# Moving some weight-block sums to accumulating DMAs, batching the dt row and local sums, and sending every SSD group through DRAM

A Trainium2 kernel in Tile, reviewed for correctness before it was run.

## The reference

~~~python
import math
import jax, jax.numpy as jnp
from jax import lax
import numpy as np
D_MODEL = 1024
BATCH = 1
SEQ = 256
DEPTH = 1
DEC_BATCH = 1
DEC_SEQ = 256
PAST_LEN = 128
GRID_W = 64
NA_HEADS = 16
NA_HEAD_DIM = 64
NA_WIDTH = NA_HEADS * NA_HEAD_DIM
WIN_R = 8
WIN_C = 16
QCB = WIN_C
KCB = 2 * WIN_C
NCB = GRID_W // QCB
SSD_EXPAND = 2
D_INNER = SSD_EXPAND * D_MODEL
SSD_HEAD_DIM = 64
SSD_HEADS = D_INNER // SSD_HEAD_DIM
SSD_GROUPS = 8
SSD_STATE = 128
SSD_CONV = 5
SSD_CHUNK = 128
CONV_CH = D_INNER + 2 * SSD_GROUPS * SSD_STATE
MEM_TOKENS = 256
MEM_HEADS = 4
MEM_HEAD_DIM = 256
MEM_WIDTH = MEM_HEADS * MEM_HEAD_DIM
N_BRANCH = 3
D_FF = 2816
IN_SIZES = (NA_WIDTH, NA_WIDTH, NA_WIDTH, MEM_WIDTH, D_INNER, CONV_CH, 2 * SSD_HEADS, N_BRANCH * D_MODEL)
IN_WIDTH = 3 * NA_WIDTH + MEM_WIDTH + D_INNER + CONV_CH + 2 * SSD_HEADS + N_BRANCH * D_MODEL
RMS_EPS = 1e-6
NEG_INF = -1e30
kernel_name = 'hybrid_na_ssd_memory_encoder'
def split_sizes(x, sizes):
    idx = [int(i) for i in np.cumsum(sizes)[:-1]]
    return jnp.split(x, idx, axis=-1)
def rms_norm(x, g):
    xf = x.astype(jnp.float32)
    y = xf * lax.rsqrt(jnp.mean(xf * xf, axis=-1, keepdims=True) + RMS_EPS)
    return (y * g.astype(jnp.float32)).astype(x.dtype)
def grouped_rms_norm(x, g, groups):
    shp = x.shape
    xg = x.reshape(shp[:-1] + (groups, shp[-1] // groups))
    return rms_norm(xg, g.reshape(groups, shp[-1] // groups)).reshape(shp)
def swiglu(x, w_gate, w_up, w_down):
    return (jax.nn.silu(x @ w_gate) * (x @ w_up)) @ w_down
def depthwise_conv(x, w, b):
    y = lax.conv_general_dilated(x, w[:, None, :], window_strides=(1,),
                                 padding=[(SSD_CONV // 2, SSD_CONV // 2)],
                                 dimension_numbers=('NWC', 'WIO', 'NWC'),
                                 feature_group_count=x.shape[-1])
    return y + b
def neighborhood_attention(q, k, v, rpb):
    bsz, t, h, dh = q.shape
    rows = t // GRID_W
    kr = min(WIN_R, rows)
    q = q.reshape(bsz, rows, GRID_W, h, dh)
    k = k.reshape(bsz, rows, GRID_W, h, dh)
    v = v.reshape(bsz, rows, GRID_W, h, dh)
    key_c0 = np.clip(np.arange(NCB) * QCB - WIN_C // 2, 0, GRID_W - KCB)
    kcol = key_c0[:, None] + np.arange(KCB)[None, :]
    qcol = np.arange(NCB)[:, None] * QCB + np.arange(QCB)[None, :]
    col_start = np.clip(qcol - WIN_C // 2, 0, GRID_W - WIN_C)
    kc = kcol[:, None, :]
    col_valid = (kc >= col_start[..., None]) & (kc < col_start[..., None] + WIN_C)
    rel_col = np.clip(kc - qcol[..., None] + WIN_C - 1, 0, 2 * WIN_C - 2)
    rpb_col = rpb.astype(jnp.float32)[:, :, rel_col]
    valid = jnp.asarray(col_valid)[None, None, :, :, None, :]
    scale = dh ** -0.5
    def row_block(r):
        rs = jnp.clip(r - kr // 2, 0, rows - kr)
        q_r = lax.dynamic_index_in_dim(q, r, axis=1, keepdims=False).reshape(bsz, NCB, QCB, h, dh)
        k_b = lax.dynamic_slice_in_dim(k, rs, kr, axis=1)[:, :, kcol]
        v_b = lax.dynamic_slice_in_dim(v, rs, kr, axis=1)[:, :, kcol]
        s = jnp.einsum('bnqhd,brnkhd->bhnqrk', q_r, k_b, preferred_element_type=jnp.float32) * scale
        rel_row = rs + jnp.arange(kr) - r + (WIN_R - 1)
        bias = jnp.transpose(rpb_col[:, rel_row], (0, 2, 3, 1, 4))
        s = jnp.where(valid, s + bias[None], NEG_INF)
        p = jax.nn.softmax(s.reshape(s.shape[:4] + (kr * KCB,)), axis=-1).reshape(s.shape)
        o = jnp.einsum('bhnqrk,brnkhd->bnqhd', p.astype(v.dtype), v_b)
        return o.reshape(bsz, GRID_W, h, dh)
    out = lax.map(row_block, jnp.arange(rows))
    return jnp.transpose(out, (1, 0, 2, 3, 4)).reshape(bsz, t, h * dh)
def ssd_chunked(x, dt, a, bm, cm):
    x = x.astype(jnp.float32)
    dt = dt.astype(jnp.float32)
    bm = bm.astype(jnp.float32)
    cm = cm.astype(jnp.float32)
    bsz, t, h, p = x.shape
    g, n = bm.shape[2], bm.shape[3]
    r = h // g
    l = SSD_CHUNK
    nc = t // l
    xc = (x * dt[..., None]).reshape(bsz, nc, l, g, r, p)
    bc = bm.reshape(bsz, nc, l, g, n)
    cc = cm.reshape(bsz, nc, l, g, n)
    a_cum = jnp.cumsum((dt * a).reshape(bsz, nc, l, g, r), axis=2)
    seg = a_cum[:, :, :, None] - a_cum[:, :, None, :]
    lower = jnp.asarray(np.tril(np.ones((l, l), dtype=bool)))[:, :, None, None]
    decay = jnp.exp(jnp.where(lower, seg, -jnp.inf))
    cb = jnp.einsum('bclgn,bcsgn->bclsg', cc, bc)
    y_diag = jnp.einsum('bclsgr,bcsgrp->bclgrp', cb[..., None] * decay, xc)
    decay_s = jnp.exp(a_cum[:, :, -1:] - a_cum)
    states = jnp.einsum('bclgn,bclgrp->bcgrpn', bc, xc * decay_s[..., None])
    chunk_decay = jnp.exp(a_cum[:, :, -1])
    def step(hs, inp):
        s, d = inp
        return hs * d[..., None, None] + s, hs
    h0 = jnp.zeros((bsz, g, r, p, n), jnp.float32)
    _, prev = lax.scan(step, h0, (jnp.moveaxis(states, 1, 0), jnp.moveaxis(chunk_decay, 1, 0)))
    prev = jnp.moveaxis(prev, 0, 1)
    y_off = jnp.einsum('bclgn,bcgrpn->bclgrp', cc, prev) * jnp.exp(a_cum)[..., None]
    return (y_diag + y_off).reshape(bsz, t, h, p)
def memory_attention(q, k, v):
    bsz, t, h, dh = q.shape
    s = jnp.einsum('bthd,bmhd->bhtm', q, k, preferred_element_type=jnp.float32) * dh ** -0.5
    pr = jax.nn.softmax(s, axis=-1).astype(v.dtype)
    return jnp.einsum('bhtm,bmhd->bthd', pr, v).reshape(bsz, t, h * dh)
def encoder_layer(x, mem, ffn1_norm, ffn1_w_gate, ffn1_w_up, ffn1_w_down, mix_norm, w_in,
                  na_q_norm, na_k_norm, na_rpb, conv_w, conv_b, dt_bias_f, dt_bias_b,
                  a_log_f, a_log_b, ssd_d, ssd_norm, mem_norm, w_mem_kv, mem_q_norm, mem_k_norm,
                  w_br_na, w_br_ssd, w_br_mem, w_out, ffn2_norm, ffn2_w_gate, ffn2_w_up, ffn2_w_down):
    bsz, t, _ = x.shape
    x = x + 0.5 * swiglu(rms_norm(x, ffn1_norm), ffn1_w_gate, ffn1_w_up, ffn1_w_down)
    u = rms_norm(x, mix_norm)
    proj = u @ w_in
    q_na, k_na, v_na, q_mem, z, xbc, dt_raw, gate_logits = split_sizes(proj, IN_SIZES)
    q_na = rms_norm(q_na.reshape(bsz, t, NA_HEADS, NA_HEAD_DIM), na_q_norm)
    k_na = rms_norm(k_na.reshape(bsz, t, NA_HEADS, NA_HEAD_DIM), na_k_norm)
    v_na = v_na.reshape(bsz, t, NA_HEADS, NA_HEAD_DIM)
    o_na = neighborhood_attention(q_na, k_na, v_na, na_rpb)
    xbc = jax.nn.silu(depthwise_conv(xbc, conv_w, conv_b))
    xs, bm, cm = split_sizes(xbc, (D_INNER, SSD_GROUPS * SSD_STATE, SSD_GROUPS * SSD_STATE))
    xs = xs.reshape(bsz, t, SSD_HEADS, SSD_HEAD_DIM)
    bm = bm.reshape(bsz, t, SSD_GROUPS, SSD_STATE)
    cm = cm.reshape(bsz, t, SSD_GROUPS, SSD_STATE)
    dt_f, dt_b = split_sizes(dt_raw.astype(jnp.float32), (SSD_HEADS, SSD_HEADS))
    dt_f = jax.nn.softplus(dt_f + dt_bias_f.astype(jnp.float32))
    dt_b = jax.nn.softplus(dt_b + dt_bias_b.astype(jnp.float32))
    a_f = -jnp.exp(a_log_f.astype(jnp.float32))
    a_b = -jnp.exp(a_log_b.astype(jnp.float32))
    y_fwd = ssd_chunked(xs, dt_f, a_f, bm, cm)
    y_bwd = jnp.flip(ssd_chunked(jnp.flip(xs, 1), jnp.flip(dt_b, 1), a_b, jnp.flip(bm, 1), jnp.flip(cm, 1)), 1)
    y_ssd = y_fwd + y_bwd + ssd_d.astype(jnp.float32)[:, None] * xs.astype(jnp.float32)
    y_ssd = y_ssd.reshape(bsz, t, D_INNER).astype(x.dtype) * jax.nn.silu(z)
    o_ssd = grouped_rms_norm(y_ssd, ssd_norm, SSD_GROUPS)
    kv_m = rms_norm(mem, mem_norm) @ w_mem_kv
    k_m, v_m = split_sizes(kv_m, (MEM_WIDTH, MEM_WIDTH))
    m = mem.shape[1]
    q_m = rms_norm(q_mem.reshape(bsz, t, MEM_HEADS, MEM_HEAD_DIM), mem_q_norm)
    k_m = rms_norm(k_m.reshape(bsz, m, MEM_HEADS, MEM_HEAD_DIM), mem_k_norm)
    v_m = v_m.reshape(bsz, m, MEM_HEADS, MEM_HEAD_DIM)
    o_mem = memory_attention(q_m, k_m, v_m)
    g_na, g_ssd, g_mem = split_sizes(jax.nn.sigmoid(gate_logits), (D_MODEL, D_MODEL, D_MODEL))
    merged = g_na * (o_na @ w_br_na) + g_ssd * (o_ssd @ w_br_ssd) + g_mem * (o_mem @ w_br_mem)
    x = x + merged @ w_out
    x = x + 0.5 * swiglu(rms_norm(x, ffn2_norm), ffn2_w_gate, ffn2_w_up, ffn2_w_down)
    return x
def setup_inputs(seed: int = 0) -> dict:
    key = jax.random.key(seed)
    ks = iter(jax.random.split(key, 64))
    def nrm(shape, scale):
        return scale * jax.random.normal(next(ks), shape, jnp.float32)
    def gain(n):
        return 1.0 + nrm((DEPTH, n), 0.02)
    def dt_bias():
        dt = jnp.exp(jax.random.uniform(next(ks), (DEPTH, SSD_HEADS), jnp.float32,
                                        minval=math.log(1e-3), maxval=math.log(1e-1)))
        return dt + jnp.log(-jnp.expm1(-dt))
    def a_log():
        return jnp.log(jax.random.uniform(next(ks), (DEPTH, SSD_HEADS), jnp.float32, minval=1.0, maxval=16.0))
    return {
        'x_prompt': nrm((BATCH, SEQ, D_MODEL), 1.0),
        'x_sample': nrm((DEC_BATCH, DEC_SEQ, D_MODEL), 1.0),
        'mem_prompt': nrm((BATCH, MEM_TOKENS, D_MODEL), 1.0),
        'mem_sample': nrm((DEC_BATCH, MEM_TOKENS, D_MODEL), 1.0),
        'ffn1_norm': gain(D_MODEL),
        'ffn1_w_gate': nrm((DEPTH, D_MODEL, D_FF), D_MODEL ** -0.5),
        'ffn1_w_up': nrm((DEPTH, D_MODEL, D_FF), D_MODEL ** -0.5),
        'ffn1_w_down': nrm((DEPTH, D_FF, D_MODEL), D_FF ** -0.5),
        'mix_norm': gain(D_MODEL),
        'w_in': nrm((DEPTH, D_MODEL, IN_WIDTH), D_MODEL ** -0.5),
        'na_q_norm': gain(NA_HEAD_DIM),
        'na_k_norm': gain(NA_HEAD_DIM),
        'na_rpb': nrm((DEPTH, NA_HEADS, 2 * WIN_R - 1, 2 * WIN_C - 1), 0.02),
        'conv_w': nrm((DEPTH, SSD_CONV, CONV_CH), SSD_CONV ** -0.5),
        'conv_b': nrm((DEPTH, CONV_CH), 0.02),
        'dt_bias_f': dt_bias(),
        'dt_bias_b': dt_bias(),
        'a_log_f': a_log(),
        'a_log_b': a_log(),
        'ssd_d': 1.0 + nrm((DEPTH, SSD_HEADS), 0.02),
        'ssd_norm': gain(D_INNER),
        'mem_norm': gain(D_MODEL),
        'w_mem_kv': nrm((DEPTH, D_MODEL, 2 * MEM_WIDTH), D_MODEL ** -0.5),
        'mem_q_norm': gain(MEM_HEAD_DIM),
        'mem_k_norm': gain(MEM_HEAD_DIM),
        'w_br_na': nrm((DEPTH, NA_WIDTH, D_MODEL), NA_WIDTH ** -0.5),
        'w_br_ssd': nrm((DEPTH, D_INNER, D_MODEL), D_INNER ** -0.5),
        'w_br_mem': nrm((DEPTH, MEM_WIDTH, D_MODEL), MEM_WIDTH ** -0.5),
        'w_out': nrm((DEPTH, D_MODEL, D_MODEL), D_MODEL ** -0.5),
        'ffn2_norm': gain(D_MODEL),
        'ffn2_w_gate': nrm((DEPTH, D_MODEL, D_FF), D_MODEL ** -0.5),
        'ffn2_w_up': nrm((DEPTH, D_MODEL, D_FF), D_MODEL ** -0.5),
        'ffn2_w_down': nrm((DEPTH, D_FF, D_MODEL), D_FF ** -0.5),
    }
def reference(x_prompt, x_sample, mem_prompt, mem_sample, ffn1_norm, ffn1_w_gate, ffn1_w_up,
              ffn1_w_down, mix_norm, w_in, na_q_norm, na_k_norm, na_rpb, conv_w, conv_b,
              dt_bias_f, dt_bias_b, a_log_f, a_log_b, ssd_d, ssd_norm, mem_norm, w_mem_kv,
              mem_q_norm, mem_k_norm, w_br_na, w_br_ssd, w_br_mem, w_out, ffn2_norm,
              ffn2_w_gate, ffn2_w_up, ffn2_w_down):
    layer_weights = (ffn1_norm, ffn1_w_gate, ffn1_w_up, ffn1_w_down, mix_norm, w_in,
                     na_q_norm, na_k_norm, na_rpb, conv_w, conv_b, dt_bias_f, dt_bias_b,
                     a_log_f, a_log_b, ssd_d, ssd_norm, mem_norm, w_mem_kv, mem_q_norm,
                     mem_k_norm, w_br_na, w_br_ssd, w_br_mem, w_out, ffn2_norm, ffn2_w_gate,
                     ffn2_w_up, ffn2_w_down)
    y_prompt = x_prompt
    y_sample = x_sample
    for l in range(DEPTH):
        w_l = [w[l] for w in layer_weights]
        y_prompt = encoder_layer(y_prompt, mem_prompt, *w_l)
        y_sample = encoder_layer(y_sample, mem_sample, *w_l)
    return (y_prompt, y_sample)
_first_inputs = setup_inputs
def setup_inputs(seed=0):
    import zlib
    import numpy as np
    out = dict(_first_inputs(seed))
    spreads = {}
    factors = {'ffn1_norm': 5.9,
     'mix_norm': 3.958,
     'na_q_norm': 8.0,
     'na_k_norm': 8.0,
     'na_rpb': 8.0,
     'conv_b': 3.852,
     'ssd_d': 8.0,
     'ssd_norm': 6.093,
     'mem_norm': 8.0,
     'mem_q_norm': 8.0,
     'mem_k_norm': 8.0,
     'ffn2_norm': 8.0}
    for name, (base, spread) in spreads.items():
        noise = np.random.default_rng([zlib.crc32(name.encode()), seed]).standard_normal(out[name].shape)
        drawn = base * np.exp(spread * noise) if base else spread * noise
        out[name] = __import__('jax').numpy.asarray(drawn.astype(out[name].dtype))
    for name, factor in factors.items():
        out[name] = (out[name] * factor).astype(out[name].dtype)
    return out
_narrow_inputs = setup_inputs
def setup_inputs(seed=0):
    out = dict(_narrow_inputs(seed))
    wider = {'na_rpb': 12.0, 'conv_b': 7.59, 'ssd_d': 12.0, 'ssd_norm': 8.77}
    for name, times in wider.items():
        mean = out[name].mean()
        out[name] = (mean + times * (out[name] - mean)).astype(out[name].dtype)
    return out
_drawn_inputs = setup_inputs
def setup_inputs(seed=0):
    import zlib
    import numpy as np
    out = dict(_drawn_inputs(seed))
    spreads = {}
    factors = {'ssd_d': 29.61}
    for name, (base, spread) in spreads.items():
        noise = np.random.default_rng([zlib.crc32(name.encode()), seed]).standard_normal(out[name].shape)
        drawn = base * np.exp(spread * noise) if base else spread * noise
        out[name] = __import__('jax').numpy.asarray(drawn.astype(out[name].dtype))
    for name, factor in factors.items():
        out[name] = (out[name] * factor).astype(out[name].dtype)
    return out
~~~

## The kernel before

This version passed the check below.

Parts that the change does not touch are left out, as marked.

~~~python
from collections import deque
import numpy as np
import concourse.bass as bass
from concourse import mybir
F32 = mybir.dt.float32
F32R = mybir.dt.float32r
I32 = mybir.dt.int32
AF = mybir.ActivationFunctionType
ALU = mybir.AluOpType
AX = mybir.AxisListType
PSUM = bass.MemoryType.PSUM
D = 1024
NT = 512
KD = 8
DFF = 2816
CBLOCKS = ((0, 512), (512, 512), (1024, 512), (1536, 512), (2048, 512), (2560, 256))
RING, DEPTH, WARM = 9, 8, 13
PRODUCTS = (1, 2, 5, 6, 3, 7, 4)
BANKS = {1: "A", 2: "D", 5: "C", 6: "A", 3: "C", 7: "A", 4: "A"}
EPS = 1e-6
MAGIC = float(0x5F3759DF)
NEG = -1e30
KEY0 = (0, 8, 24, 32)
STRIP0 = (16, 8, 8, 0)
COL_V, COL_QM, COL_Z, COL_X, COL_B, COL_C, COL_DT, COL_G = (
    2048, 3072, 4096, 6144, 8192, 9216, 10240, 10304)
class Item:
    def __init__(self, src, nk, m, loads, sums=()):
        self.src, self.nk, self.m, self.loads, self.sums = src, nk, m, list(loads), list(sums)
ITEMS = []
def add_item(*args, **kw):
    ITEMS.append(Item(*args, **kw))
    return len(ITEMS) - 1
def plain(mat, k0, nk, col, m):
    n = f"c{len(ITEMS)}"
    return add_item(n, nk, m, [(n, (mat, k0, nk, col, m))])
def seven(kind, p, key, block, nh):
    out = []
    for h in range(nh):
        n = lambda b: f"{kind}{key}.{h}.{b}"
        blk = lambda b: block(int(b[1]) - 1, int(b[2]) - 1, h)
        loads, src, sums = {1: (["B11"], "B11", []), 2: (["B21"], "B21", []), 5: (["B12"], "B11", [("B11", "B12")]),
                            6: (["B22"], "B11", [("B11", "B22")]), 3: ([], "B22", []), 7: ([], "B12", [("B12", "B22")]),
                            4: (["B21."], "B11", [("B11", "B21.")])}[p]
        _, _, nk, _, m = blk("B11")
        it = add_item(n(src), nk, m, [(n(b), blk(b)) for b in loads], [tuple(n(b) for b in t) for t in sums])
        out.append((kind, (*key, p, h, nh), [it]))
    return out
def make_plan():
    s = []
    def a(kind, key, mat, col, ks=((0, 8),), m=128):
        s.append((kind, key, [plain(mat, k0, nk, col, m) for k0, nk in ks]))
    def quad(kind, q, mat, col):
        for c in range(4):
            s.append((kind, (q, c), [plain(mat, 2 * c, 2, col, 512)]))
    def ffn(f):
        before = None
        for ci, (c0, w) in enumerate(CBLOCKS + ((DFF, 0),)):
            n, down = w // 256, list(range(4)) if before else []
            def next_down():
                if down:
                    mp = down.pop(0)
                    s.append(("d", (f, ci - 1, mp), [plain(f + "_w_down", before[0], before[1], 256 * mp, 256)]))
            def part(p, ci=ci, c0=c0, w=w, n=n):
                s.extend(seven("gu", p, (f, ci), lambda i, j, h: (f + ("_w_up", "_w_gate")[j], 4 * i + 4 // n * h, 4 // n, c0, w), n))
            if f == "ffn1" and ci == 0:
                for j, mat in enumerate(("_w_up", "_w_gate")):
                    for c in range(4):
                        n = 1 if j == c == 0 else 2
                        s.append(("pl", (f, j, c), [plain(f + mat, 2 * c + i, n, c0, w) for i in range(0, 2, n)]))
            else:
                for p in PRODUCTS if w else ():
                    if p == 4 and ci == 0:
                        rest = part
                        continue
                    part(p)
                    if p == 1 and ci == 1 and f == "ffn2":
                        rest(4)
                    if p in ((5, 6, 3, 7) if n == 2 else (5, 3, 7, 4)):
# ... lines 80 to 91 left out
    quad("vm", 1, "w_mem_kv", 1536)
    a("dt", 0, "w_in", COL_DT, m=64)
    sets = [("qm", 0, COL_QM, COL_QM + 512), ("v", 0, COL_V, COL_V + 512), ("qk", 0, 0, 1024), ("qk", 1, 512, 1536)]
    def sv(i, p):
        kind, c, *cols = sets[i]
        s.extend(seven("sv", p, (kind, c), lambda i, j, h: ("w_in", 4 * i + 2 * h, 2, cols[j], 512), 2))
    for i in range(4):
        for p in PRODUCTS[:-1]:
            sv(i, p)
            if p == 1 and i:
                sv(i - 1, 4)
    for j in range(8):
        gate("mem", j)
        if j == 0:
            sv(3, 4)
        if j > 1:
            branch("mem", j - 2)
# ... lines 109 to 111 left out
    for g in range(8):
        for i, (ct, col) in enumerate(((16 + g, COL_B + 128 * g), (24 + g, COL_C + 128 * g), (2 * g, COL_X + 256 * g),
                                       (2 * g + 1, COL_X + 256 * g + 128))):
            a("conv", (g, ct), "w_in", col)
            if i in (2, 3) and light:
                f, j = light.pop(0)
                f("na", j)
        a("z", (g, 0), "w_in", COL_Z + 256 * g)
# ... lines 120 to 122 left out
    for j0 in (0, 4):
        for hf in range(2):
            for j in range(j0, j0 + 4):
                s.append(("bs", (j, hf), [plain("w_br_ssd", 8 * hf, 8, 128 * j, 128)]))
    for m in (0, 4, 1, 5, 2, 6, 3, 7):
        a("wo", m, "w_out", m * 128)
    ffn("ffn2")
    return s
PLAN = make_plan()
CHUNKS = list(dict.fromkeys(c for it in ITEMS for _, c in it.loads))
OFFS = dict(zip(CHUNKS, np.concatenate([[0], np.cumsum([128 * nk * m for _, _, nk, _, m in CHUNKS])]).tolist()))
WTOTAL = sum(128 * nk * m for _, _, nk, _, m in CHUNKS)
USES, SPLITS = {}, {}
for _i, _it in enumerate(ITEMS):
    for _n in [_it.src] + [t[1] for t in _it.sums]:
        USES[_n] = USES.get(_n, 0) + 1
    SPLITS.setdefault(_it.src, []).append(_i)
PCOLS = {}
_n = 0
for _name, _w in (("ffn1", 8), ("mix", 8), ("mem", 8), ("ffn2", 8), ("cw", 160), ("cb", 32), ("qn", 1), ("kn", 1),
                  ("mqn", 2), ("mkn", 2), ("sn", 16), ("dd", 16)):
    PCOLS[_name] = _n
    _n += _w
NPAR = _n
NCONST = 128 * 8
KEEP, EARLY, PG = 6, 4, 54
TEMPS = set("vr vm vl omr onr or rw e f e2 ca cb xt yq dg jk jn pm pmT nt npT bi st qbd kT nv mq ut mr a2h a2l s1 u2 p5 up sg af sf".split())
class Layer:
    def __init__(self, tc, ctx, aps):
        self.tc, self.nc, self.a = tc, tc.nc, aps
        nc = self.nc
        self.T, self.V, self.S, self.G = nc.tensor, nc.vector, nc.scalar, nc.gpsimd
        pool = lambda name, bufs, **kw: ctx.enter_context(tc.tile_pool(name=name, bufs=bufs, **kw))
        self.pc = pool("pc", 1)
        self.pg = pool("pg", PG)
        self.pt = pool("pt", 21)
        self.pf = pool("pf", RING)
        self.pw = pool("pw", 3)
        self.ps_ = pool("psm", 12)
        self.pm = pool("pm", 5, space=PSUM)
        self.pd = pool("pd", 3, space=PSUM)
        self.dr = pool("dr", 1, space=bass.MemoryType.DRAM)
        self.uid = 0
        self.pending = []
# ... lines 167 to 171 left out
        self.base, self.su = None, {}
        self.n_made = self.n_part = self.n_split = self.n_sum = 0
    def name(self, p):
        self.uid += 1
        return f"{p}{self.uid}"
    def g(self, dt=F32, p="g", shape=(128, 512)):
        pl = self.pt if p in TEMPS else self.pg
        return pl.tile(list(shape), dt, tag="g", name=self.name(p))
    def small(self, n, p="s"):
        return self.ps_.tile([128, n], F32, tag="s%d" % (8 if n <= 8 else 32), name=self.name(p))
    def bank(self, p="m"):
        pl = self.pm if p in ("m", "q", "ac") else self.pd
        return pl.tile([128, 512], F32, tag="m", name=self.name(p))
    def par(self, name, i=0, rows=slice(0, 128)):
        c = PCOLS[name] + i
        return self.params[rows, c:c + 1]
    def link(self, n=1):
        while n and self.chain:
            self.chain.popleft()()
            n -= 1
    def tt(self, out, a, b, op):
        self.V.tensor_tensor(out=out, in0=a, in1=b, op=op)
        self.link()
    def ts(self, out, a, s1, op0, s2=None, op1=None):
        if op1 is None:
            self.V.tensor_scalar(out=out, in0=a, scalar1=s1, scalar2=None, op0=op0)
        else:
            self.V.tensor_scalar(out=out, in0=a, scalar1=s1, scalar2=s2, op0=op0, op1=op1)
        self.link()
    def stt(self, out, a, s, b, op0, op1):
        self.V.scalar_tensor_tensor(out=out, in0=a, scalar=s, in1=b, op0=op0, op1=op1)
        self.link()
    def act(self, out, x, f, **kw):
        self.S.activation(out=out, in_=x, func=f, **kw)
    def sub_hi(self, lo, x, hi):
        self.tt(lo, x, hi.bitcast(F32), ALU.subtract)
    def split_tile(self, x, p):
        hi, lo = self.g(F32R, p + "h"), self.g(F32R, p + "l")
        self.S.copy(hi, x)
# ... lines 211 to 217 left out
    def rsqrt(self, src, n, inv):
        v, y, t = self.small(n, "v"), self.small(n, "y"), self.small(n, "t")
        V, add = self.V, self.chain.append
        add(lambda: V.tensor_scalar(out=v, in0=src, scalar1=inv, scalar2=EPS, op0=ALU.mult, op1=ALU.add))
        add(lambda: V.tensor_scalar(out=y.bitcast(I32), in0=v.bitcast(I32), scalar1=-0.5, scalar2=MAGIC,
# ... lines 223 to 228 left out
    def fetch(self, upto):
        while self.n_made <= min(upto, len(ITEMS) - 1):
            for n, chunk in ITEMS[self.n_made].loads[self.n_part:]:
                if len(self.live) >= RING:
                    return
                self.live[n] = t = self.pf.tile([128, 1024], F32, tag="raw", name=self.name("wr"))
                size = chunk[2] * chunk[4]
                src = self.a["w"][OFFS[chunk]:OFFS[chunk] + 128 * size].rearrange("(p n) -> p n", p=128)
                self.nc.sync.dma_start(out=t[:, :size], in_=src)
                self.n_part += 1
            self.n_made, self.n_part = self.n_made + 1, 0
    def drop(self, n):
        self.left[n] -= 1
        if not self.left[n]:
            del self.live[n]
    def sums(self, upto):
        while self.n_sum <= min(upto, len(ITEMS) - 1):
            it = ITEMS[self.n_sum]
            if it.sums:
                self.fetch(self.n_sum)
            for d, x in it.sums:
                assert all(j < self.n_split or j >= self.n_sum for j in SPLITS[d])
                d, v = (self.live[z][:, :it.nk * it.m] for z in (d, x))
                self.tt(d, d, v, ALU.add)
                self.drop(x)
            self.n_sum += 1
    def ahead(self, ci):
        for i in range(self.n_split, min(ci + 3, len(ITEMS))):
            it = ITEMS[i]
            self.fetch(i + self.depth)
            self.sums(i + 1)
            n = it.nk * it.m
            t = self.live[it.src]
            if it.m == 64:
                both = self.pw.tile([128, 1024], F32R, tag="hi", name=self.name("wh"))
                v = both.rearrange("p (k m) -> p k m", k=it.nk)
                raw = t[:, :n].rearrange("p (k m) -> p k m", k=it.nk)
                self.S.copy(v[:, :, :64], raw)
                self.tt(v[:, :, 64:], raw, v[:, :, :64].bitcast(F32), ALU.subtract)
                self.drop(it.src)
                self.split[i] = v
                self.n_split = i + 1
                continue
            hi = self.pw.tile([128, 1024], F32R, tag="hi", name=self.name("wh"))
            lo = self.pw.tile([128, 1024], F32R, tag="lo", name=self.name("wl"))
            self.S.copy(hi[:, :n], t[:, :n])
            self.tt(lo[:, :n], t[:, :n], hi[:, :n].bitcast(F32), ALU.subtract)
            self.drop(it.src)
            v = lambda z: z[:, :n].rearrange("p (k m) -> p k m", k=it.nk)
            self.split[i] = (v(hi), v(lo))
            self.n_split = i + 1
    def later(self, key, gen, need=()):
        self.queue.append((key, gen, need, self.n_slot))
    def step(self):
        for item in list(self.active) + [None]:
            if item is None:
                if len(self.active) >= self.width or not self.queue:
                    return
                _, _, need, born = self.queue[0]
                if born == self.n_slot or not all(k in self.done for k in need):
                    return
                item = self.queue.popleft()
                self.active.append(item)
            try:
                next(item[1])
            except StopIteration:
                self.done.add(item[0])
                self.active.remove(item)
    def require(self, *keys):
        while not all(k in self.done for k in keys):
            if self.pending:
                self.evacuate()
# ... lines 301 to 306 left out
    def run(self):
        self.setup()
        for kind, key, items in PLAN:
            pre = getattr(self, "pre_" + kind, None)
            if pre:
                pre(key)
            evac = getattr(self, "do_" + kind)(key, items)
            self.evacuate()
            if evac:
                self.pending.append(evac)
            if kind != "sv" or key[3]:
                self.step()
            if kind == "gate" and key[0] == "ssd":
                self.step()
            self.n_slot += 1
        self.evacuate()
    def setup(self):
        nc = self.nc
        self.consts = self.pc.tile([128, NCONST], F32, name="consts")
        self.params = self.pc.tile([128, NPAR], F32, name="params")
        dma = nc.sync.dma_start
        self.x, self.depth = [], 0
        self.xs_start("ffn1")
        self.warm()
        dma(out=self.params[:, :32], in_=self.a["params"][:, :32])
        for i, ks in enumerate(((0,), (1,), (2, 3), (4, 5), (6, 7))):
            for k in ks:
                self.x.append(self.g(p="x"))
                dma(out=self.x[k], in_=self.a["xT"][:, k, :])
            self.fetch(i)
            for n in range(2):
                for k in ks:
                    p, r = (((1, 0), (0, 1)) if k < 4 else ((2, 0), (4, 1)))[n]
                    self.factor_x(p, k % 4, k, r)
                if n == 0 and i < 3:
                    self.ahead(i - 2)
        self.depth = DEPTH
        dma(out=self.consts[:, :256], in_=self.a["consts"][:, :256])
        self.fetch(6)
        dma(out=self.params[:, 32:], in_=self.a["params"][:, 32:])
        dma(out=self.consts[:, 256:], in_=self.a["consts"][:, 256:])
        c = lambda i, n=1: self.consts[:, 128 * i:128 * (i + n)]
        self.ident, self.ones, self.gele, self.lege = c(0), c(1), c(3, 2), c(6, 2)
        self.tri = (c(2, 2), c(4, 2))
        self.tok = self.pc.tile([128, 4, 128], F32, name="tokd")
        self.dtrow = self.pc.tile([128, 128], F32, name="dtrow")
        rows = self.a["dtrow"]
        dma(out=self.dtrow, in_=bass.AP(rows.tensor, rows.offset, [[0, 128], [1, 128]]))
        self.lots = self.pc.tile([128, 4, 64], F32, name="lots")
        self.half = self.pc.tile([128, 32], F32, name="half")
        self.merged, self.gus = [None] * 8, {}
        self.oraw = {}
        self.o = {}
        self.scr_x = self.dr.tile([KD, 128, NT], F32, name="scr_x")
        self.scr_m = self.dr.tile([NT, D], F32, name="scr_m")
        self.scr_b = {n: self.dr.tile([8, 128, NT], F32, name="scr_" + n) for n in ("om", "on")}
        self.scr_v = self.dr.tile([NT, D], F32, name="scr_v")
        self.scr_r = self.dr.tile([2, 32, 2, 256], F32, name="scr_r")
        self.scr_n = self.dr.tile([8, 4, 128], F32, name="scr_n")
        self.scr_o = self.dr.tile([16, 128, NT], F32, name="scr_o")
        for k in range(4):
            self.later(("X", "ffn1", k), self.t_x(k))
        self.later(("R", "ffn1"), self.t_squares())
        c0 = PCOLS["sn"]
        self.ts(self.half, self.params[:, c0:c0 + 32], 0.5, ALU.mult)
    def warm(self):
        z = self.g(p="af")
        self.G.memset(z, 0.0)
        y = self.small(2, "wm")
        self.G.memset(y, 0.0)
        self.act(y[:, :1], y[:, 1:], AF.Copy)
        ps = self.bank("wm")
        for _ in range(WARM):
            self.T.matmul(ps[:, :256], z[:, :128], z[:, :256], start=True, stop=True)
    def xs_start(self, which):
        self.acc, self.gname = None, which
        self.xs = {p: [None, None] for p in (0, *PRODUCTS)}
        self.rf = self.pc.tile([128, 8], F32, name="rf" + which)
    def sq_tile(self, x):
# ... lines 386 to 389 left out
        else:
            self.tt(self.acc, self.acc, q, ALU.add)
    def factor(self, p, k):
        if k % 2 == 0:
            n = "a2" if p == 0 else "s"
            self.xs[p][k // 2] = (self.g(F32R, n + "h"), self.g(F32R, n + "l"))
        return (z[:, k % 2 * 256:k % 2 * 256 + 256] for z in self.xs[p][k // 2])
    def factor_x(self, p, k, kt, r):
        hi, lo = self.factor(p, k)
# ... lines 399 to 401 left out
    def t_x(self, k):
# ... lines 403 to 410 left out
        self.stt(half(s2), half(s5), -1.0, a1[:, :256], ALU.mult, ALU.subtract)
        self.tt(half(s7), a1[:, :256], a1[:, 256:], ALU.subtract)
        if k % 2 == 0:
            return
        yield
        self.xs[5][k // 2] = self.split_tile(s5, "s")
        self.xs[6][k // 2] = self.split_tile(s2, "s")
        yield
        for kk in (k - 1, k):
# ... lines 420 to 459 left out
    def rows_to_cols(self, *accs):
# ... lines 461 to 465 left out
        return ps
    def spread(self, col):
        dg = self.g(p="dg")
        for t in range(4):
            self.chain.append(lambda t=t: self.V.tensor_scalar(
                out=dg[:, t * 128:(t + 1) * 128], in0=self.ident, scalar1=col[:, t:t + 1], scalar2=None, op0=ALU.mult))
        return dg
    def spread_mm(self, dg):
        self.link(99)
        ps = self.bank("R")
# ... lines 476 to 479 left out
    def t_R(self, acc):
# ... lines 481 to 485 left out
        self.V.tensor_copy(self.R, ps)
    def unit(self, cis, xs, m=128, bank="m", c0=0, keep=False):
        ps = self.bank(bank)
        n = sum(ITEMS[c].nk for c in cis)
# ... lines 490 to 500 left out
    def product(self, p, h, nh, cis, w):
# ... lines 502 to 524 left out
        return banks if h == nh - 1 else None
    def quad(self, key, cis, xs):
        _, c = key
        if c == 0:
# ... lines 529 to 661 left out
    def t_mem(self):
# ... lines 663 to 681 left out
        self.rm = self.pc.tile([128, 4], F32, name="rm")
# ... lines 683 to 742 left out
    def do_sv(self, key, cis):
# ... lines 744 to 783 left out
        return evac
    def t_qkm(self, raw, gain, dst, q):
        ss = self.small(8, "ss")
        for t in range(4):
# ... lines 788 to 808 left out
    def t_am(self, h, b):
# ... lines 810 to 846 left out
        for ct in range(2):
# ... lines 848 to 853 left out
            if not first:
                self.nc.sync.dma_start(out=self.scr_b["om"][k], in_=self.o.pop(("omr", k)))
    def t_back(self, n, ks):
        raw = []
        for k in ks:
# ... lines 859 to 862 left out
        for k, r in zip(ks, raw):
            self.o[n, k] = self.split_tile(r, "om")
    def t_qkn(self, raw):
        ss = self.small(32, "ns")
        for t in range(4):
# ... lines 868 to 876 left out
    def t_na(self, pr):
        V, S, T = self.V, self.S, self.T
# ... lines 879 to 1031 left out
    def pre_wo(self, m):
        if m == 0:
            self.evacuate()
            self.xo = self.os = None
            self.xs_start("ffn2")
    def do_wo(self, m, cis):
        ps = self.unit(cis, self.merged)
        def evac():
# ... lines 1040 to 1042 left out
            else:
                self.factor_x(2, m - 4, m, 0)
                self.later(("X", "ffn2", m - 4), self.t_x(m - 4))
                self.factor_x(4, m - 4, m, 1)
            self.sq_tile(self.x[m])
            if m == 7:
                self.later(("R", "ffn2"), self.t_r(self.acc))
        return evac
    def do_dt(self, key, cis):
        ps = self.bank()
        ci, = cis
        self.ahead(ci)
        w = self.split.pop(ci)
        for k in range(KD):
            xh, xl = self.u[k]
            self.T.matmul(ps, w[:, k, :], xh, start=k == 0, stop=False, skip_group_check=True)
            self.T.matmul(ps[:64], w[:, k, :64], xl, start=False, stop=k == KD - 1, skip_group_check=True)
        def evac():
            self.later("dt", self.t_dt(ps))
        return evac
    def t_dt(self, ps):
        V, S, T = self.V, self.S, self.T
        r = slice(0, 64)
        four = lambda z: z.rearrange("p (t c) -> p t c", t=4)
        raw = self.g(p="dt")
        S.copy(raw, ps)
        yield
        ps = self.bank("dtT")
        for t in range(4):
            c = slice(t * 128, (t + 1) * 128)
            T.transpose(ps[:, c], raw[:, c], self.ident)
        v, m, e, z, w = (self.g(p="dt")[:, :256] for _ in range(5))
        tk = self.tok
        row = lambda i: self.dtrow[:, 64 * i:64 * i + 64].unsqueeze(1).to_broadcast([128, 4, 64])
        self.tt(four(v), four(ps)[:, :, 0:64], row(0), ALU.add)
        self.tt(four(v), four(ps)[:, :, 64:128], four(v), ALU.add)
        self.ts(m, v, 0.0, ALU.max)
        self.stt(e, v, -1.0, v, ALU.mult, ALU.min)
        self.act(e, e, AF.Exp)
        yield
        self.ts(w, e, 2.0, ALU.add)
        V.reciprocal(w, w)
        self.tt(z, e, w, ALU.mult)
        yield
        self.tt(w, z, z, ALU.mult)
        self.ts(e, w, 1.0 / 15, ALU.mult)
        for k in (13, 11, 9, 7, 5, 3):
            self.stt(e, e, 1.0 / k, w, ALU.add, ALU.mult)
            if k == 9:
                yield
        self.stt(e, e, 1.0, z, ALU.add, ALU.mult)
        self.stt(tk[:, :, 0:64], four(e), 2.0, four(m), ALU.mult, ALU.add)
        self.act(self.dtrow[:, 64:], self.dtrow[:, 64:], AF.Exp)
        self.stt(tk[:, :, 64:128], tk[:, :, 0:64], -1.0, row(1), ALU.mult, ALU.mult)
        yield
        rs = self.g(p="rs").rearrange("p (b l) -> p b l", b=2)
        for b in range(2):
            ps = self.bank("row")
            pv = ps.rearrange("p (c d l) -> p c d l", c=2, d=2)
            for c in range(2):
                T.matmul(pv[r, c], tk[:, 2 * b + c, 64:128], self.tri[c], start=True, stop=True)
            for d in range(2):
                q = slice(32 * d, 32 * d + 32)
                V.tensor_copy(rs[q, b, :].rearrange("p (c l) -> p c l", c=2), pv[q, :, d, :])
        for d in range(2):
            self.nc.sync.dma_start(out=self.scr_r[:, :, d, :].rearrange("b h l -> h b l"), in_=rs[32 * d:32 * d + 32])
        yield
        ps = self.bank("loc")
        pv = ps[:, :256].rearrange("p (t c) -> p t c", t=4)
        for t in range(4):
            for d in range(2):
                T.matmul(pv[:, t, 32 * d:32 * d + 32], self.tri[t % 2][:, 128 * d:128 * d + 128],
                         tk[:, t, 64 + 32 * d:96 + 32 * d], start=True, stop=True)
        V.tensor_copy(self.lots, pv)
    def do_conv(self, key, cis):
        g, ct = key
        ps = self.unit(cis, self.u)
        def evac():
            y = self.g(p="cv")
            cw = lambda k: self.par("cw", 5 * ct + k)
            self.act(y, ps, AF.Identity, scale=cw(2), bias=self.par("cb", ct))
            yv, pv = (z.rearrange("p (b l) -> p b l", b=2) for z in (y, ps))
            for k in (0, 1, 3, 4):
                d = k - 2
                o = slice(max(0, -d), 256 - max(0, d))
                i = slice(max(0, d), 256 - max(0, -d))
                self.stt(yv[:, :, o], pv[:, :, i], cw(k), yv[:, :, o], ALU.mult, ALU.add)
            t = self.g(p="ct")
            self.act(t, y, AF.Tanh, scale=0.5)
            self.stt(y, t, 1.0, y, ALU.add, ALU.mult)
            self.o[("cv", ct)] = y
            if ct == 2 * g + 1:
                self.later(("ssd", g), self.t_ssd(g), ("dt",))
        return evac
    def do_z(self, key, cis):
# ... lines 1138 to 1145 left out
    def rows(self, g, i, b, hp):
        t = self.g(p="rw")
        sr = self.scr_r
        src = bass.AP(sr.tensor, sr.offset + (b * 32 + 4 * g + 2 * i + hp) * 512, [[0, 128], [1, 512]])
        self.nc.sync.dma_start(out=t, in_=src)
        return t.rearrange("p (d l) -> p d l", d=2)
    def t_ssd(self, g):
        V, S, T = self.V, self.S, self.T
        order = [(0, 0), (0, 1), (1, 0), (1, 1)]
        heads = [(i, b, hp) for i, b in order for hp in range(2)]
        rw = {n: self.rows(g, *heads[n]) for n in range(2)}
        xs = [self.o.pop(("cv", 2 * g + i)) for i in range(2)]
        bm, cm = self.o.pop(("cv", 16 + g)), self.o.pop(("cv", 24 + g))
        xt = []
        for i in range(2):
            ps = self.bank("xT")
            for t in range(4):
                s = slice(t * 128, (t + 1) * 128)
                T.transpose(ps[:, s], xs[i][:, s], self.ident)
            x = self.g(p="xt")
            S.copy(x, ps)
            xt.append(x)
        yield
        ca, cb = [], self.g(p="cb").rearrange("p (b c l) -> p b c l", b=2, c=2)
        two = lambda m: m.rearrange("p (c l) -> p c l", c=2)
        for b in range(2):
            ps = self.bank("CB")
            for st in range(2):
                T.matmul(ps[:, st * 256:(st + 1) * 256], bm[:, b * 256 + st * 128:b * 256 + (st + 1) * 128],
                         cm[:, b * 256:(b + 1) * 256], start=True, stop=True)
            pv = ps.rearrange("p (k l) -> p k l", k=4)
            c = self.g(p="ca").rearrange("p (k l) -> p k l", k=4)
            self.stt(c[:, 0:4:3, :], pv[:, 0:4:3, :], 0.125, two(self.lege), ALU.mult, ALU.mult)
            self.stt(cb[:, b], pv[:, 0:4:3, :], 0.125, two(self.gele), ALU.mult, ALU.mult)
            self.act(c[:, 1:3, :], pv[:, 1:3, :], AF.Copy, scale=0.125)
            ca.append(c)
        yield
        e2s = {}
        def first(r, i, b, hp):
            if hp == 0:
                e2s[i, b] = self.g(p="e2").rearrange("p (h k l) -> p h k l", h=2, k=2)
            e2 = e2s[i, b] if hp == 0 else e2s.pop((i, b))
            h = 4 * g + 2 * i + hp
            t0, t1 = 2 * b, 2 * b + 1
            dt = lambda t, d: self.tok[:, t, 32 * d + h:32 * d + h + 1]
            lc = lambda t, d: self.lots[:, t, 32 * d + h:32 * d + h + 1]
            e = self.g(p="e").rearrange("p (k l) -> p k l", k=4)
# ... lines 1193 to 1199 left out
            self.act(e2[:, hp], e2[:, hp], AF.Exp, scale=-1.0)
            ops = ((e[:, 0:2], dt(t0, 0), ca[b][:, 0:2]), (e[:, 2:4], dt(t1, 1), ca[b][:, 2:4]),
                   (e2[:, hp, 0], dt(t0, 1), cb[:, b, 0]), (e2[:, hp, 1], dt(t1, 0), cb[:, b, 1]))
            return e, e2[:, hp], ops
        def second(e, e2, ops):
            for x, d, c in ops:
                self.stt(x, x, d, c, ALU.mult, ALU.mult)
            self.tt(e[:, 0:4:3], e[:, 0:4:3], e2, ALU.add)
        ws, y = {}, []
        yb = None
        for n in range(10):
            if n < 6:
                rw[n + 2] = self.rows(g, *heads[n + 2])
            if n in (5, 9):
                i = heads[n - 3][0]
                yb = self.bank("y")
                for b in range(2):
                    w = [ws.pop(n - 5 + 2 * b), ws.pop(n - 4 + 2 * b)]
                    for st in range(2):
                        for hp in range(2):
                            T.matmul(yb[64 * hp:64 * hp + 64, b * 256:(b + 1) * 256],
                                     xt[i][:, (2 * b + st) * 128 + 64 * hp:(2 * b + st) * 128 + 64 * hp + 64],
                                     w[hp][0][:, 2 * st:2 * st + 2, :], start=st == 0, stop=st == 1)
            if 1 <= n < 9:
                second(*ws[n - 1])
            if n < 8:
                ws[n] = first(rw.pop(n), *heads[n])
            if n in (5, 9):
                v = xs[i]
                c = 16 + 2 * g + i
                self.stt(v, v, self.half[:, c:c + 1], yb, ALU.mult, ALU.add)
                self.tt(v, v, self.o.pop(("z", g, i)), ALU.mult)
                q = self.g(p="yq")
                self.act(q, v, AF.Square)
                y.append(q)
            yield
        self.tt(y[0], y[0], y[1], ALU.add)
        r = self.rsqrt(self.rows_to_cols(y[0])[:, 0:4], 4, 1.0 / 1024)
        if g < KEEP:
            for i in range(2):
                self.nc.sync.dma_start(out=self.scr_o[2 * g + i], in_=xs[i])
            yield
            self.link(99)
            self.nc.sync.dma_start(out=self.scr_n[g].rearrange("t p -> p t"), in_=r)
            return
        dg = self.spread(r)
        yield
        ps = self.spread_mm(dg)
        for i in range(2):
            self.scale_o(g, i, xs[i], ps)
            self.oraw[2 * g + i] = xs[i]
    def scale_o(self, g, i, v, r):
        self.stt(v, v, self.half[:, 2 * g + i:2 * g + i + 1], r, ALU.mult, ALU.mult)
    def t_os(self, g):
        ks = (2 * g, 2 * g + 1)
        if g < KEEP:
            r, sn = self.g(p="rw"), self.scr_n
            self.nc.sync.dma_start(out=r, in_=bass.AP(sn.tensor, sn.offset + g * 512, [[0, 128], [1, 512]]))
            for k in ks:
                self.oraw[k] = self.g(p="or")
                self.nc.sync.dma_start(out=self.oraw[k], in_=self.scr_o[k])
            yield
            yield
            for i in range(2):
                self.scale_o(g, i, self.oraw[ks[i]], r)
        for k in ks:
            self.os[k] = self.split_tile(self.oraw.pop(k), "os")
def layer_kernel(tc, aps):
    from contextlib import ExitStack
    with ExitStack() as ctx:
        lay = Layer(tc, ctx, aps)
        if True:
            lay.run()
def layout(inp):
    f = lambda n: np.asarray(inp[n], dtype=np.float32)
    mats = {n: f(n)[0] for n in ("ffn1_w_gate", "ffn1_w_up", "ffn1_w_down", "w_in", "w_mem_kv", "w_br_na", "w_br_ssd",
                                 "w_br_mem", "w_out", "ffn2_w_gate", "ffn2_w_up", "ffn2_w_down")}
    w = np.empty((WTOTAL,), np.float32)
    for (mat, k0, nk, col, m), o0 in OFFS.items():
        blk = mats[mat][k0 * 128:(k0 + nk) * 128, col:col + m].reshape(nk, 128, m)
        w[o0:o0 + 128 * nk * m].reshape(128, nk, m)[:] = blk.transpose(1, 0, 2)
    def chan(a, b):
        t = np.concatenate([f(a)[0], f(b)[0]], axis=0).T
        return np.ascontiguousarray(t.reshape(KD, 128, NT).transpose(1, 0, 2))
    p = np.zeros((128, NPAR), np.float32)
# ... lines 1285 to 1289 left out
    put("mem", cols(f("mem_norm")[0]))
    put("ffn2", cols(f("ffn2_norm")[0]))
    put("cw", f("conv_w")[0].reshape(5, 32, 128).transpose(2, 1, 0).reshape(128, 160))
    put("cb", cols(f("conv_b")[0]))
    put("qn", np.tile(f("na_q_norm")[0], 2)[:, None])
    put("kn", np.tile(f("na_k_norm")[0], 2)[:, None])
    put("mqn", cols(f("mem_q_norm")[0]))
    put("mkn", cols(f("mem_k_norm")[0]))
    put("sn", cols(f("ssd_norm")[0]))
    put("dd", cols(np.repeat(f("ssd_d")[0], 64)))
    dtrow = np.concatenate([f(n)[0] for n in ("dt_bias_f", "dt_bias_b", "a_log_f", "a_log_b")])
    i = np.arange(128)
    c = np.zeros((128, NCONST), np.float32)
    j, l = i[:, None], i[None]
    tri = [j == l, np.ones((128, 128)), -1.0 * (j > l), j >= l, j <= l, -1.0 * (j < l), j <= l, j >= l]
    for k, t in enumerate(tri):
        c[:, 128 * k:128 * (k + 1)] = t
    n, kc = np.arange(4), np.arange(32)
# ... lines 1308 to 1317 left out
    rel = np.where(ok, np.clip(col[i // 64] - (i % 16)[:, None, None] - 1, 0, 30), 31)
    row = np.arange(4)[None] - r[:, None] + 7
    strip = np.stack([rpb[hd][row[:, None, :, None], rel[:, :, None, :]].reshape(128, 256) for hd in range(16)])
    strip = strip.reshape(8, 2, 128, 256).transpose(0, 2, 1, 3)
    return {"w": w, "xT": chan("x_prompt", "x_sample"), "memT": chan("mem_prompt", "mem_sample"), "params": p, "dtrow": dtrow,
            "consts": c, "strip": np.ascontiguousarray(strip.reshape(8, 128, 512))}
def build(arrays):
    import concourse.bacc as bacc
    import concourse.tile as tile
    nc = bacc.Bacc("TRN2", target_bir_lowering=False, num_devices=1, dynamic_dma_scratch_size=1024)
    aps = {n: nc.dram_tensor("in_" + n, a.shape, F32, kind="ExternalInput").ap() for n, a in arrays.items()}
    aps["out"] = nc.dram_tensor("out_0", (KD, 128, NT), F32, kind="ExternalOutput").ap()
# ... lines 1330 to 1341 left out
~~~

## The change

The change takes load off VectorE and TensorE. For the last q/k set and the first two ffn2 blocks, the in-place sums of weight blocks run as accumulating DMAs from the GpSimd queue, issued one item earlier to hide their latency. The dt stage handles both sequences with one matmul per chunk half, using a compact `la` tile in place of the upper half of `tok`. All eight SSD groups now take the existing DRAM route to the output projection, which removes the resident special case, and the warm-up gets shorter.

~~~diff
--- before.py
+++ after.py
@@ -13,9 +13,9 @@
 NT = 512
 KD = 8
 DFF = 2816
 CBLOCKS = ((0, 512), (512, 512), (1024, 512), (1536, 512), (2048, 512), (2560, 256))
-RING, DEPTH, WARM = 9, 8, 13
+RING, DEPTH, WARM = 9, 8, 9
 PRODUCTS = (1, 2, 5, 6, 3, 7, 4)
 BANKS = {1: "A", 2: "D", 5: "C", 6: "A", 3: "C", 7: "A", 4: "A"}
 EPS = 1e-6
 MAGIC = float(0x5F3759DF)
@@ -26,8 +26,9 @@
     2048, 3072, 4096, 6144, 8192, 9216, 10240, 10304)
 class Item:
     def __init__(self, src, nk, m, loads, sums=()):
         self.src, self.nk, self.m, self.loads, self.sums = src, nk, m, list(loads), list(sums)
+        self.dma = False
 ITEMS = []
 def add_item(*args, **kw):
     ITEMS.append(Item(*args, **kw))
     return len(ITEMS) - 1
@@ -43,8 +44,9 @@
                             6: (["B22"], "B11", [("B11", "B22")]), 3: ([], "B22", []), 7: ([], "B12", [("B12", "B22")]),
                             4: (["B21."], "B11", [("B11", "B21.")])}[p]
         _, _, nk, _, m = blk("B11")
         it = add_item(n(src), nk, m, [(n(b), blk(b)) for b in loads], [tuple(n(b) for b in t) for t in sums])
+        ITEMS[it].dma = bool(sums) and (kind == "sv" and key == ("qk", 1) or kind == "gu" and key in (("ffn2", 0), ("ffn2", 1)))
         out.append((kind, (*key, p, h, nh), [it]))
     return out
 def make_plan():
     s = []
@@ -144,9 +146,9 @@
     PCOLS[_name] = _n
     _n += _w
 NPAR = _n
 NCONST = 128 * 8
-KEEP, EARLY, PG = 6, 4, 54
+EARLY, PG = 4, 54
 TEMPS = set("vr vm vl omr onr or rw e f e2 ca cb xt yq dg jk jn pm pmT nt npT bi st qbd kT nv mq ut mr a2h a2l s1 u2 p5 up sg af sf".split())
 class Layer:
     def __init__(self, tc, ctx, aps):
         self.tc, self.nc, self.a = tc, tc.nc, aps
@@ -246,11 +248,15 @@
             it = ITEMS[self.n_sum]
             if it.sums:
                 self.fetch(self.n_sum)
             for d, x in it.sums:
-                assert all(j < self.n_split or j >= self.n_sum for j in SPLITS[d])
+                if any(self.n_split <= j < self.n_sum for j in SPLITS[d]):
+                    return
                 d, v = (self.live[z][:, :it.nk * it.m] for z in (d, x))
-                self.tt(d, d, v, ALU.add)
+                if it.dma:
+                    self.G.dma_start(out=d, in_=v, accum_op=ALU.add)
+                else:
+                    self.tt(d, d, v, ALU.add)
                 self.drop(x)
             self.n_sum += 1
     def ahead(self, ci):
         for i in range(self.n_split, min(ci + 3, len(ITEMS))):
@@ -276,8 +282,10 @@
             self.drop(it.src)
             v = lambda z: z[:, :n].rearrange("p (k m) -> p k m", k=it.nk)
             self.split[i] = (v(hi), v(lo))
             self.n_split = i + 1
+            if i + 2 < len(ITEMS) and ITEMS[i + 2].dma:
+                self.sums(i + 2)
     def later(self, key, gen, need=()):
         self.queue.append((key, gen, need, self.n_slot))
     def step(self):
         for item in list(self.active) + [None]:
@@ -347,16 +355,15 @@
         dma(out=self.consts[:, 256:], in_=self.a["consts"][:, 256:])
         c = lambda i, n=1: self.consts[:, 128 * i:128 * (i + n)]
         self.ident, self.ones, self.gele, self.lege = c(0), c(1), c(3, 2), c(6, 2)
         self.tri = (c(2, 2), c(4, 2))
-        self.tok = self.pc.tile([128, 4, 128], F32, name="tokd")
+        self.tok = self.pc.tile([128, 4, 64], F32, name="tokd")
         self.dtrow = self.pc.tile([128, 128], F32, name="dtrow")
         rows = self.a["dtrow"]
         dma(out=self.dtrow, in_=bass.AP(rows.tensor, rows.offset, [[0, 128], [1, 128]]))
         self.lots = self.pc.tile([128, 4, 64], F32, name="lots")
         self.half = self.pc.tile([128, 32], F32, name="half")
         self.merged, self.gus = [None] * 8, {}
-        self.oraw = {}
         self.o = {}
         self.scr_x = self.dr.tile([KD, 128, NT], F32, name="scr_x")
         self.scr_m = self.dr.tile([NT, D], F32, name="scr_m")
         self.scr_b = {n: self.dr.tile([8, 128, NT], F32, name="scr_" + n) for n in ("om", "on")}
@@ -1090,30 +1097,31 @@
             self.stt(e, e, 1.0 / k, w, ALU.add, ALU.mult)
             if k == 9:
                 yield
         self.stt(e, e, 1.0, z, ALU.add, ALU.mult)
-        self.stt(tk[:, :, 0:64], four(e), 2.0, four(m), ALU.mult, ALU.add)
+        self.stt(tk, four(e), 2.0, four(m), ALU.mult, ALU.add)
         self.act(self.dtrow[:, 64:], self.dtrow[:, 64:], AF.Exp)
-        self.stt(tk[:, :, 64:128], tk[:, :, 0:64], -1.0, row(1), ALU.mult, ALU.mult)
-        yield
-        rs = self.g(p="rs").rearrange("p (b l) -> p b l", b=2)
+        la = self.g(p="dt")[:, :256].rearrange("p (c b h) -> p c b h", c=2, b=2)
+        for c in range(2):
+            self.stt(la[:, c], tk[:, c::2, :], -1.0, row(1)[:, :2], ALU.mult, ALU.mult)
+        yield
+        rs = self.g(p="rs")[:, :256]
+        ps = self.bank("row")
+        pv = ps.rearrange("p (c d l) -> p c d l", c=2, d=2)
+        for c in range(2):
+            T.matmul(pv[:, c], la[:, c].rearrange("p b h -> p (b h)"), self.tri[c], start=True, stop=True)
         for b in range(2):
-            ps = self.bank("row")
-            pv = ps.rearrange("p (c d l) -> p c d l", c=2, d=2)
-            for c in range(2):
-                T.matmul(pv[r, c], tk[:, 2 * b + c, 64:128], self.tri[c], start=True, stop=True)
             for d in range(2):
-                q = slice(32 * d, 32 * d + 32)
-                V.tensor_copy(rs[q, b, :].rearrange("p (c l) -> p c l", c=2), pv[q, :, d, :])
-        for d in range(2):
-            self.nc.sync.dma_start(out=self.scr_r[:, :, d, :].rearrange("b h l -> h b l"), in_=rs[32 * d:32 * d + 32])
+                q = slice(64 * b + 32 * d, 64 * b + 32 * d + 32)
+                V.tensor_copy(rs[q].rearrange("p (c l) -> p c l", c=2), pv[q, :, d, :])
+                self.nc.sync.dma_start(out=self.scr_r[b, :, d, :], in_=rs[q])
         yield
         ps = self.bank("loc")
         pv = ps[:, :256].rearrange("p (t c) -> p t c", t=4)
-        for t in range(4):
+        for c in range(2):
             for d in range(2):
-                T.matmul(pv[:, t, 32 * d:32 * d + 32], self.tri[t % 2][:, 128 * d:128 * d + 128],
-                         tk[:, t, 64 + 32 * d:96 + 32 * d], start=True, stop=True)
+                T.matmul(pv[:, c::2, 32 * d:32 * d + 32], self.tri[c][:, 128 * d:128 * d + 128],
+                         la[:, c, :, 32 * d:32 * d + 32], start=True, stop=True)
         V.tensor_copy(self.lots, pv)
     def do_conv(self, key, cis):
         g, ct = key
         ps = self.unit(cis, self.u)
@@ -1234,37 +1242,28 @@
                 y.append(q)
             yield
         self.tt(y[0], y[0], y[1], ALU.add)
         r = self.rsqrt(self.rows_to_cols(y[0])[:, 0:4], 4, 1.0 / 1024)
-        if g < KEEP:
-            for i in range(2):
-                self.nc.sync.dma_start(out=self.scr_o[2 * g + i], in_=xs[i])
-            yield
-            self.link(99)
-            self.nc.sync.dma_start(out=self.scr_n[g].rearrange("t p -> p t"), in_=r)
-            return
-        dg = self.spread(r)
-        yield
-        ps = self.spread_mm(dg)
         for i in range(2):
-            self.scale_o(g, i, xs[i], ps)
-            self.oraw[2 * g + i] = xs[i]
+            self.nc.sync.dma_start(out=self.scr_o[2 * g + i], in_=xs[i])
+        yield
+        self.link(99)
+        self.nc.sync.dma_start(out=self.scr_n[g].rearrange("t p -> p t"), in_=r)
     def scale_o(self, g, i, v, r):
         self.stt(v, v, self.half[:, 2 * g + i:2 * g + i + 1], r, ALU.mult, ALU.mult)
     def t_os(self, g):
         ks = (2 * g, 2 * g + 1)
-        if g < KEEP:
-            r, sn = self.g(p="rw"), self.scr_n
-            self.nc.sync.dma_start(out=r, in_=bass.AP(sn.tensor, sn.offset + g * 512, [[0, 128], [1, 512]]))
-            for k in ks:
-                self.oraw[k] = self.g(p="or")
-                self.nc.sync.dma_start(out=self.oraw[k], in_=self.scr_o[k])
-            yield
-            yield
-            for i in range(2):
-                self.scale_o(g, i, self.oraw[ks[i]], r)
+        r, sn = self.g(p="rw"), self.scr_n
+        self.nc.sync.dma_start(out=r, in_=bass.AP(sn.tensor, sn.offset + g * 512, [[0, 128], [1, 512]]))
+        raw = []
         for k in ks:
-            self.os[k] = self.split_tile(self.oraw.pop(k), "os")
+            raw.append(self.g(p="or"))
+            self.nc.sync.dma_start(out=raw[-1], in_=self.scr_o[k])
+        yield
+        yield
+        for i, k in enumerate(ks):
+            self.scale_o(g, i, raw[i], r)
+            self.os[k] = self.split_tile(raw[i], "os")
 def layer_kernel(tc, aps):
     from contextlib import ExitStack
     with ExitStack() as ctx:
         lay = Layer(tc, ctx, aps)
~~~

## The check

The check is the build for the chip, then a run in the instruction-level simulator with its race detector on. The run must end, and the outputs must be finite and agree with the reference within bounds. The ways it can end:

A. it passes
B. a data race: two accesses to the same memory (SBUF, PSUM or DRAM) that nothing orders, a PSUM bank conflict among them
C. a semaphore race: a wait that different increments can meet, or an increment or clear that is not ordered with a wait and can change what the wait sees
D. deadlock or hang: instructions wait on each other for ever, whether the build finds the cycle, the simulator stops, or the run times out
E. NaN or inf turns up in an output or on the way
F. wrong values: finite, but they differ from the reference by more than the check allows
G. a read of memory that was never written or still holds another tile's data, or an access out of bounds
H. the build refuses the kernel: no space, an operand or instruction that the hardware rules do not allow, or a check of the builder such as low-precision accumulation
I. the chip stops the program with an error

## The review, before the run

**Accumulating DMAs on the weight ring (least trusted).** `self.G.dma_start(out=d, in_=v, accum_op=ALU.add)` is fp32 to fp32, SBUF to SBUF, `[128, 1024]`. The Trainium skill's DMA page ties accumulation to the GpSimd path, and that is the path used. Source and destination are different ring tiles.

The same page says two DMAs on one queue are not ordered by the queue, so each pair is checked for a semaphore path:
- `B11 += B12` (product 5) is followed by the ScalarE copy and VectorE subtract of `B11`. Product 6's `B11 += B22` must wait for both readers.
- Product 7 writes `B12`, which product 5's DMA read. The pair is ordered by tile tracking.
- A dropped `x` slot is refilled by a sync load, which waits for every accessor of the old tile, the accumulating DMA included.

**Descriptor space.** `dynamic_dma_scratch_size=1024` is small. One transfer is 128 rows of 4 KiB, about 9 descriptors a side per engine (perhaps 17 if the destination is read separately). Read as bytes per ring partition, 1024 holds 64 descriptors of 16 bytes, so one transfer fits. Only 24 such DMAs exist in all. A stricter builder limit is the main residual risk.

**`sums` returning instead of asserting.** In `ahead`, `sums(i + 1)` runs with `n_split == i`. For `n_sum <= i` the range `n_split <= j < n_sum` is empty, so item i's own sum is always done before its split. A postponed item is retried on the next trip. Each item has at most one pair, so an early return cannot repeat a sum.

The early call `sums(i + 2)` after split i: for product 6 of half 0 in the last q/k set and in ffn2 block 0, the conflicting split (product 5, half 0) is item i itself, already counted since `n_split = i + 1`.

**Ring capacity.** Loads are fetched in item order. For product 5 of the last set, the live chunks needed are two `B11`, one `B21` and `B12`, well under 9. For ffn2 block 0's delayed product 4, the old `B11` pair, the new `B11` pair and the `B21.` pair make 6. No missing `live` entry was found, and earlier drops only free space.

**dt layout.** `la[:, c]` takes `tk[:, c::2, :]`, so t = 2b + c. It is contiguous as (b h), giving output partition 64b + 32d + head. `q = slice(64 * b + 32 * d, ...)` matches, with starts 0, 32, 64 and 96. `scr_r[b, :, d, :]` receives `[32, 256]`, the same layout `rows` reads.

The local matmul writes `pv[:, c::2, 32d:32d+32]` from `la[:, c, :, 32d:32d+32]`, both `[128, 2, 32]`. `tri[t % 2]` equals `tri[c]`.

Several `start=True` matmuls share a bank on disjoint columns. By the skill's PSUM page this clears bits, not data, and nothing accumulates there. The old code did the same.

**`tok` shrink.** The visible readers index at most column 63 (`32 * d + h`). The old columns 64 to 127 are replaced by `la` in all visible uses.

**Slots.** `la` lives in the 54-slot pool across two yields, where the old code held nothing. One or two steps earlier four or five dt tiles are live, so the dt peak does not rise. Exhaustion would need another task to fill the pool in just those steps. Groups 6 and 7 no longer hold four `cv` tiles.

**SSD through DRAM.** `scr_o` has 16 entries and `scr_n` has 8, so groups 6 and 7 are in range. Old `t_os` popped `oraw` in its first step, so `t_ssd` had already finished by then. The new writes are traced no later than that same end step. Up to three extra `pt` tiles per group appear after the last SSD task has released its own.

**Rest.** `spread` still serves `t_R`. DMA sums no longer call `link()`, but the visible consumers force `link(99)`. The `wm` bank is never read, so the shorter warm-up is harmless. fp32 addition gives the same values on either engine.

Chances: A 77, B 4, C 2, D 5, E 1, F 3, G 2, H 5, I 1.

Forecast: A.

## The result

The version passed the check. It also gave the right result on a Trainium2 chip.

## Which parts matter

Each of these was run through the same check:

- the change without its part at lines 250 to 280 (from `assert all(j < self.n_split or j >= self.n_sum for j in SPLITS[d])`) of the kernel before: passed the check
- the change without its part at lines 1094 to 1115 (from `self.stt(tk[:, :, 0:64], four(e), 2.0, four(m), ALU.mult, ALU.add)`) of the kernel before: was refused by the build ("IndexError: slice (Some(64), Some(128), None) for dimension 2 is out of range [0, 64] for [128, 4, 64] /   line 1270, in layer_kernel: lay.run() /   line 326, in run: self.step()")

## Why

**In-place block sums on the GpSimd queue.** `self.G.dma_start(out=d, in_=v, accum_op=ALU.add)` reads and rewrites `d`. The Trainium skill's DMA page says nothing protects those bytes in between, and that the queue does not order two DMAs; only a completion semaphore does.

Here the waits that Tile places on the readers in between supply that order.
- Product 5 adds `B12` into `B11`. The split `self.S.copy(hi[:, :n], t[:, :n])` and the subtract then read `B11`.
- Product 6 adds `B22` into the same `B11`. It overwrites what the split reads, so it waits for the split, which waits for the first DMA.
- `self.drop(x)` only changes Python bookkeeping. The slot is refilled only after every access to the old tile, the DMA included.

The same code with hand-placed semaphores and no wait between products 5 and 6 could lose an addend (not run).

**The early call.** In the last q/k set, with two halves, the items run 5.0, 5.1, 6.0, 6.1. After item 5.0 is split, `n_split` is its index plus one, and `self.sums(i + 2)` reaches 6.0. The test `self.n_split <= j < self.n_sum` then covers 5.1 alone, which splits the other half's `B11`, so the sum may be traced. One item more of lead would name a block whose split is not yet traced. The new `return` postpones such a sum; without that guard, the sum would enter the split of the earlier product (not run).

At 6.1, two each of `B11`, `B12` and `B22` must be live, 6 of `RING` 9; blocks fetched ahead may fill the rest. `fetch` loads in item order, so later blocks cannot take the place of one that is needed.

The change without its part at lines 250 to 280 passed. The other edits therefore do not depend on the DMA sums, and both ways of adding meet the bounds.

**The dt stage.** `la[:, c]` is filled from `tk[:, c::2, :]`, so its columns run b, then 32d + head. As the stationary operand it puts that order on 128 output partitions. `q = slice(64 * b + 32 * d, 64 * b + 32 * d + 32)` picks the matching block, and `scr_r[b, :, d, :]` keeps the layout that `rows` reads. Splitting `tk` into halves instead of `c::2` would mix chunk and sequence and give finite wrong decays (not run).

The "row" outputs fill 2 × 256 = 512 columns. The "loc" outputs cover every (t, d) block once. Each matmul has `start=True`, which by the skill's PSUM page clears status bits and not data, so neighbouring columns survive.

**The narrower `tok`.** The printed readers stop at column 32·1 + 31 = 63. The run without the dt part at lines 1094 to 1115 was refused with `slice (Some(64), Some(128), None) for dimension 2 is out of range [0, 64] for [128, 4, 64]`. So the shrink needs the new dt stage; the new stage without the shrink was not run.

**All groups through DRAM.** The write of `scr_n[g]` stands in the last step of `t_ssd`, where the old code set `oraw`. `t_os` reads it in its first step, where the old code popped `oraw` for groups 6 and 7. The old pop would have failed had the order been otherwise, and the new accesses stand at the same steps. `self.link(99)` comes before the store of `r`, so the deferred rsqrt instructions are already traced. Without it the store could read an unfinished `r` (not run).

**Not settled.** No run isolates the SSD route, the shorter warm-up, the early call or the new `return`. In the items counted here the `return` is never taken, but that rests on reading the plan. How much descriptor space was left under `dynamic_dma_scratch_size=1024` is not shown, only that it was enough.

## On a chip

The skill's DMA page says that another DMA's write that lands between an accumulating DMA's read and its write is lost. A run on a Trainium2 chip gave the right result; it is one report, and it does not show how much timing margin there is.

## The review in hindsight

The review was right. The deciding step was tracing the readers between products: "Product 6's `B11 += B22` must wait for both readers." Together with the check that the conflicting split "is item i itself, already counted since `n_split = i + 1`", it closed the riskiest place. The argument that old `t_os` popped `oraw` in its first step closed the DRAM order without the left-out lines.

Two flaws remain. "fp32 addition gives the same values on either engine" was asserted; nothing printed gives the rounding of the DMA adder, and the runs show only that both forms meet the bounds. The ring count used product 5 and the delayed product 4. It skipped product 6, where the early call has two each of `B11`, `B12` and `B22` live; that count is also 6, so the conclusion stands. The builder limit on descriptors, called the main residual risk, was a fair doubt given `dynamic_dma_scratch_size=1024`; the build accepted the kernel.

## What to carry to other kernels

When an in-place sum moves from a compute engine to an accumulating DMA, list each other access of the same destination and each write of the source, and find the semaphore wait that separates it from the DMA, directly or through an instruction in between, because sharing a queue does not make one DMA's writes land before another DMA's accesses. When such a sum is issued earlier, recount which readers of the old value are already traced at that point. When a tile is narrowed, search every slice of it: here the old dt code against the narrower `tok` was refused at build.
